# A change to a kernel

A Trainium2 kernel in Tile for eight cores. Each change is traced through the code before it is run; then its result is given, and at the end why.

## The inputs

From the reference program:

~~~python
D_MODEL = 1024
BATCH = 1
SEQ = 1024
DEPTH = 1
MEM_LEN = 256
NORM_EPS = 1e-5
D_FF = 2816
SSD_WIDTH = D_MODEL // 2
DIFF_WIDTH = D_MODEL - SSD_WIDTH
SSD_HEAD_DIM = 64
SSD_HEADS = SSD_WIDTH // SSD_HEAD_DIM
SSD_GROUPS = 2
SSD_STATE = 128
SSD_CONV = 5
SSD_CHUNK = 128
SSD_CONV_DIM = SSD_WIDTH + 2 * SSD_GROUPS * SSD_STATE
DIFF_HEADS = 4
DIFF_HEAD_DIM = DIFF_WIDTH // (2 * DIFF_HEADS)
DIFF_V_DIM = 2 * DIFF_HEAD_DIM
ROPE_THETA = 500000.0
ROPE_DIM = DIFF_HEAD_DIM // 4
Q_BLOCK = 128
XATTN_HEADS = 4
XATTN_HEAD_DIM = D_MODEL // XATTN_HEADS
IN_SSD = SSD_WIDTH + SSD_CONV_DIM + 2 * SSD_HEADS
IN_DIFF = 3 * DIFF_WIDTH
D_IN_PROJ = IN_SSD + IN_DIFF
kernel_name = "hybrid_ssd_diffattn_macaron_encoder"
~~~

The reference program's inputs, by name, type and shape, before any split over the cores:

~~~text
x: bfloat16 [1, 1024, 1024]
mem: bfloat16 [1, 256, 1024]
ffn1_norm_g: bfloat16 [1, 1024]
ffn1_w_gate: bfloat16 [1, 1024, 2816]
ffn1_w_up: bfloat16 [1, 1024, 2816]
ffn1_w_down: bfloat16 [1, 2816, 1024]
mix_norm_g: bfloat16 [1, 1024]
w_in: bfloat16 [1, 1024, 3088]
conv_w: bfloat16 [1, 5, 1024]
conv_b: bfloat16 [1, 1024]
dt_bias_fwd: bfloat16 [1, 8]
dt_bias_bwd: bfloat16 [1, 8]
A_log_fwd: bfloat16 [1, 8]
A_log_bwd: bfloat16 [1, 8]
D_skip: bfloat16 [1, 8]
ssd_norm_g: bfloat16 [1, 512]
lambda_q1: bfloat16 [1, 64]
lambda_k1: bfloat16 [1, 64]
lambda_q2: bfloat16 [1, 64]
lambda_k2: bfloat16 [1, 64]
diff_subln_g: bfloat16 [1, 128]
w_out: bfloat16 [1, 1024, 1024]
xattn_norm_g: bfloat16 [1, 1024]
mem_norm_g: bfloat16 [1, 1024]
xattn_w_q: bfloat16 [1, 1024, 1024]
xattn_w_kv: bfloat16 [1, 1024, 2048]
xattn_w_o: bfloat16 [1, 1024, 1024]
ffn2_norm_g: bfloat16 [1, 1024]
ffn2_w_gate: bfloat16 [1, 1024, 2816]
ffn2_w_up: bfloat16 [1, 1024, 2816]
ffn2_w_down: bfloat16 [1, 2816, 1024]
final_norm_g: bfloat16 [1024]
~~~

## The kernel

This version passes the check below. Parts that the changes do not touch are left out, as marked.

~~~python
import math
import numpy as np
import ml_dtypes
import concourse.bass as bass
import concourse.tile as tile
from concourse import libnrt, mybir
BF = mybir.dt.bfloat16
F32 = mybir.dt.float32
HF = mybir.dt.float16
AF = mybir.ActivationFunctionType
OP = mybir.AluOpType
AX = mybir.AxisListType
GROUPS = [list(range(8))]
EPS = 1e-5
DBG = None
def input_shard_spec():
    pair = ("core_a", "core_b")
    return {
        "x": (None, pair, None),
        "ffn1_w_gate": (None, None, "hbm"),
        "ffn1_w_up": (None, None, "hbm"),
        "ffn1_w_down": (None, "hbm", None),
        "ffn2_w_gate": (None, None, "hbm"),
        "ffn2_w_up": (None, None, "hbm"),
        "ffn2_w_down": (None, "hbm", None),
        "xattn_w_q": (None, "hbm", pair),
        "xattn_w_o": (None, pair, "hbm"),
    }
def _bf(a):
    return np.asarray(a, dtype=np.float32).astype(ml_dtypes.bfloat16)
def _tables():
    i = np.arange(128)
    row, col = i[:, None], i[None, :]
    mats = [row == col, row <= col, row >= col, row > col, row < col]
    for k in (0, 1, 3, 4):
        mats.append(0.5 * (row == col + k - 2))
    mats.append((row % 16) == col)
    cb = np.concatenate([m.astype(np.float32) for m in mats], axis=1)
    inv = 1.0 / (500000.0 ** (np.arange(0, 16, 2, dtype=np.float32) / np.float32(16)))
    ang = np.arange(1024, dtype=np.float32)[:, None] * inv[None, :].astype(np.float32)
    c, s = np.cos(ang), np.sin(ang)
    rope = np.concatenate([c, c, -s, s], axis=1).astype(np.float32)
    halo = np.zeros((8, 33, 2, 128), np.float32)
    halo[:, 32, 0, :] = 1
    for r in range(8):
        if r > 0:
            halo[r, 2 * (r - 1), 0, 0] = 1
            halo[r, 2 * (r - 1) + 1, 0, 1] = 1
            halo[r, 2 * (r - 1) + 1, 1, 0] = 1
        if r < 7:
            halo[r, 16 + 2 * (r + 1), 0, 127] = 1
            halo[r, 16 + 2 * (r + 1), 1, 126] = 1
            halo[r, 16 + 2 * (r + 1) + 1, 1, 127] = 1
    e = np.arange(8)
    cc = np.zeros((128, 16 + 16 + 256 + 16), np.float32)
    cp = i // 16
    cc[:, 0:8] = cp[:, None] < e[None, :]
    cc[:, 8:16] = cp[:, None] > e[None, :]
    cc[:, 16:32] = (i % 16)[:, None] == np.arange(16)[None, :]
    cc[0:8, 32:160] = e[:, None] > cp[None, :]
    cc[0:8, 160:288] = e[:, None] < cp[None, :]
    cc[0:8, 288:296] = e[:, None] < e[None, :]
    cc[0:8, 296:304] = e[:, None] > e[None, :]
    return cb, rope, halo, cc
def kernel(tc, ins, outs):
    nc = tc.nc
    V, A, P, T, S = nc.vector, nc.scalar, nc.gpsimd, nc.tensor, nc.sync
    cb_np, rope_np, halo_np, cc_np = _tables()
    cb_d = nc.inline_tensor(cb_np.astype(np.float16), name="cb_tab")
    rope_d = nc.inline_tensor(rope_np, name="rope_tab")
    halo_d = nc.inline_tensor((0.5 * halo_np).reshape(264, 256).astype(np.float16), name="halo_tab")
    cc_d = nc.inline_tensor(cc_np, name="cc_tab")
    pid = nc.sync.partition_id()
    par = pid % 2
    hx = pid // 2
    import contextlib
    es = contextlib.ExitStack()
    with es:
        cst = es.enter_context(tc.tile_pool(name="cst", bufs=1))
        wdp = es.enter_context(tc.tile_pool(name="wdp", bufs=1))
        ring = es.enter_context(tc.tile_pool(name="ring", bufs=6))
        t4p = es.enter_context(tc.tile_pool(name="t4p", bufs=1))
        xfp = es.enter_context(tc.tile_pool(name="xfp", bufs=2))
        t2p = es.enter_context(tc.tile_pool(name="t2p", bufs=10))
        t10p = es.enter_context(tc.tile_pool(name="t10p", bufs=1))
        smp = es.enter_context(tc.tile_pool(name="smp", bufs=16))
        dgp = es.enter_context(tc.tile_pool(name="dgp", bufs=5))
        pp1 = es.enter_context(tc.psum_pool(name="pp1", bufs=4))
        pp2 = es.enter_context(tc.psum_pool(name="pp2", bufs=2))
        def t2(shape, dt=HF, name="t2"):
            return t2p.tile(shape, dt, name=name, tag="t2")
        def sm(w, name="sm"):
            return smp.tile([128, w], F32, name=name, tag="sm")
        def p1(shape, dt=F32, name="p1"):
            return pp1.tile(shape, dt, name=name, tag="p1")
        def p2(shape, dt=F32, name="p2"):
            return pp2.tile(shape, dt, name=name, tag="p2")
        kv_all = cst.tile([128, 8, 1024], HF, name="kv_all")
        m_all = cst.tile([128, 8, 1024], HF, name="m_all")
        n_all = cst.tile([128, 8, 1024], HF, name="n_all")
        part1 = cst.tile([128, 1024], HF, name="part1")
        halo = cst.tile([33, 2, 1024], HF, name="halo")
        sx = cst.tile([128, 1024], HF, name="sx")
        prev = cst.tile([128, 1024], HF, name="prev")
        tots = cst.tile([8, 16], F32, name="tots")
        part2 = part1
        loads = []
        SYNC = mybir.DependencyInfo(mybir.DependencyClass.Sync, mybir.DependencyReason.DATA)
        def after(inst, dep):
            tc.add_manual_dep(inst.ins, dep.ins.name, SYNC, reason="load order")
        def ld(out, in_, gate=None, lag=4):
            d = S.dma_start(out=out, in_=in_)
            if len(loads) >= lag:
                after(d, loads[-lag])
            if gate is not None:
                after(d, gate)
            loads.append(d)
            return d
        cb = cst.tile([128, 10, 128], HF, name="cb")
        x_own = t2([128, 1024], BF, "x_own")
        x_par = t2([128, 1024], BF, "x_par")
        grow1 = cst.tile([8, 128], BF, name="grow1")
        gu_s = [ins[f"ffn1_w_{k}"][0].rearrange("(t p) f -> p t f", p=128) for k in ("gate", "up")]
        gu0 = ring.tile([128, 8, 2, 256], BF, name="gu", tag="ring")
        ld(gu0[:, 0:4, 0, :], gu_s[0][:, 0:4, 0:256])
        S.dma_start(out=x_own[:], in_=ins["x"][0, bass.ds(par * 128, 128), :])
        S.dma_start(out=x_par[:], in_=ins["x"][0, bass.ds(128 - par * 128, 128), :])
        A.dma_start(out=cb[:, 0, :], in_=cb_d[:, 0:128])
        convr = n_all[0:1, 0:5, :].bitcast(BF)
        A.dma_start(out=convr, in_=ins["conv_w"][0:1, :, :])
        A.dma_start(out=halo[32:33, 0, :].bitcast(BF), in_=ins["conv_b"][:, :])
        A.dma_start(out=grow1[:], in_=ins["ffn1_norm_g"][0].rearrange("(r p) -> r p", p=128))
        ident = cb[:, 0, :]
        Tle, Tge, Ggt, Glt = (cb[:, i, :] for i in (1, 2, 3, 4))
        ones = cst.tile([128, 128], HF, name="ones")
        V.memset(ones[:], 1.0)
        mhalf = cst.tile([128, 4], F32, name="mhalf")
        V.memset(mhalf[:], -0.5)
        rmul = cst.tile([128, 3], F32, name="rmul")
        for i, v in enumerate((32.0, 4.0, 16.0)):
            V.memset(rmul[:, i:i + 1], v)
        dummy = cst.tile([128, 4], F32, name="dummy")
        A.activation(out=dummy[:, 0:1], in_=mhalf[:, 0:1], func=AF.Silu)
        identb = cst.tile([128, 128], BF, name="identb")
        V.tensor_copy(out=identb[:], in_=ident)
        convw = cst.tile([128, 5, 1024], BF, name="convw")
        P.partition_broadcast(convw[:], convr)
        V.memset(halo[32:33, 1, :], 0.0)
        A.activation(out=halo[32:33, 0, :], in_=halo[32:33, 0, :].bitcast(BF), func=AF.Copy)
        gcol = cst.tile([128, 45], F32, name="gcol")
        gps1 = p1([128, 8], BF, name="gps1")
        T.transpose(gps1[:], grow1[:], identb[0:8, 0:8])
        V.tensor_copy(out=gcol[:, 0:8], in_=gps1[:])
        ET = mybir.EngineType
        msched = contextlib.ExitStack()
        msched.enter_context(tc.manual_schedule(engines={ET.PE, ET.DVE, ET.Activation, ET.Pool}))
        def rstd_of(ssq, n, w, name="rstd"):
            r = sm(w, name)
            V.tensor_scalar(out=r[:], in0=ssq, scalar1=n * EPS, scalar2=None, op0=OP.add)
            P.tensor_tensor(out=r[:], in0=r[:], in1=mhalf[:, 0:w], op=OP.pow)
            return r
        def diag_of(r, mul, name="diag"):
            d = dgp.tile([128, 128], HF, name=name, tag="diag")
            V.tensor_scalar(out=d[:], in0=ident, scalar1=r, scalar2=mul, op0=OP.mult, op1=OP.mult)
            return d
        def sumsq(src):
            acc = sm(2, "acc")
            junk = t2([128, 1024], BF, "junk")
            A.activation(out=junk[:, 0:512], in_=src[:, 0:512], func=AF.Square, accum_out=acc[:, 0:1])
            V.scalar_tensor_tensor(out=junk[:, 512:1024], in0=src[:, 512:1024], scalar=1.0, in1=src[:, 512:1024],
                                   op0=OP.mult, op1=OP.mult, accum_out=acc[:, 1:2])
            r = sm(1, "rstd")
            V.scalar_tensor_tensor(out=r[:], in0=acc[:, 0:1], scalar=1024 * EPS, in1=acc[:, 1:2], op0=OP.add, op1=OP.add)
            P.tensor_tensor(out=r[:], in0=r[:], in1=mhalf[:, 0:1], op=OP.pow)
            return r
        hs2 = [slice(0, 512), slice(512, 1024)]
        def fold_half(xb, goff, dst, j):
            ps = p1([128, 4, 128], HF, name="nT")
            for b in range(4):
                kt = 4 * j + b
                T.transpose(ps[:, b, :], xb[:, kt * 128:(kt + 1) * 128], ident)
            V.tensor_tensor(out=dst[:, 4 * j:4 * j + 4, :], in0=ps[:],
                            in1=gcol[:, goff + 4 * j:goff + 4 * j + 4].unsqueeze(2).broadcast_to([128, 4, 128]), op=OP.mult)
        def fold_sq(xb, acc, j):
            junk = t2([128, 512], BF, "junk")
            A.activation(out=junk[:], in_=xb[:, hs2[j]], func=AF.Square, accum_out=acc[:, j:j + 1])
        def fold_rs(acc):
            r = sm(1, "rstd")
            V.scalar_tensor_tensor(out=r[:], in0=acc[:, 0:1], scalar=1024 * EPS, in1=acc[:, 1:2], op0=OP.add, op1=OP.add)
            P.tensor_tensor(out=r[:], in0=r[:], in1=mhalf[:, 0:1], op=OP.pow)
            rs = sm(3, "rs3")
            P.tensor_tensor(out=rs[:], in0=r[:, 0:1].broadcast_to([128, 3]), in1=rmul[:], op=OP.mult)
            return rs
        def send_to(cc, dst_of, src, sem_of, target_of, gather=None):
            for arm in tc.SwitchCoreId([mybir.EngineType.Pool], n=128):
                r = arm.logical % 8
                base = arm.logical - r
                dp = libnrt.logical_to_physical_core_id(base + target_of(r), 0)
                if gather is None or r != 0:
                    pa = libnrt.PhysicalAddress.from_phys(dp, node_id=0)
                    mask = libnrt.get_dma_mask_from_physical(int(arm) % 128, dp)
                    cc.remote_dma(dst_of(r), src, remote_sem=sem_of(r), pid=pa.pnc, routing_id=pa.rid, dma_engine_mask=mask)
                else:
                    for q in range(1, 8):
                        n = bin(libnrt.get_dma_mask_from_physical(libnrt.logical_to_physical_core_id(base + q, 0), dp)).count("1")
                        cc.wait_inc(sem_of(q), n, acquire=[gather(q)])
        def load_gu(nm, c):
            a = c * 256
            w = 128 if c == 5 else 256
            t = gu0 if nm == "ffn1" and c == 0 else ring.tile([128, 8, 2, 256], BF, name="gu", tag="ring")
            for i, k in enumerate(("gate", "up")):
                src = ins[f"{nm}_w_{k}"][0].rearrange("(t p) f -> p t f", p=128)
                for q in range(2):
                    if nm == "ffn1" and c + i + q == 0:
                        continue
                    ld(t[:, 4 * q:4 * q + 4, i, 0:w], src[:, 4 * q:4 * q + 4, a:a + w], lag=8 if nm == "ffn1" else 4)
            return t
        def load_wd(nm, wd, gate=None):
            src = ins[f"{nm}_w_down"][0].rearrange("(t p) m -> p t m", p=128)
            for a in range(0, 11, 2):
                b = min(a + 2, 11)
                ld(wd[:, a:b, :], src[:, a:b, :], gate=gate, lag=8 if nm == "ffn1" else 4)
        rsb = cst.tile([128, 2, 128], HF, name="rsb")
        def row_of(r):
            ps = p1([128, 128], name="row")
            T.matmul(ps[:], ones[:], diag_of(r, 32.0)[:], start=True, stop=True)
            return ps
        def ffn(gu, wd, cc, sems, part, xres, fin, early, mid_at, hook=lambda k: None, mid=lambda: None, half=None):
            act = t10p.tile([128, 11, 256], HF, name="act", tag="t10")
            prev_ft = []
            def mm(ps, ft, a, b, lo=0, hi=8):
                w = gu[ft // 2]
                o = (ft % 2) * 128
                for i in range(2):
                    for kt in range(lo, hi):
                        T.matmul(ps[:, i, a * 128:b * 128], w[:, kt, i, o:o + 128], hT[:, a:b, kt, :], start=kt == 0, stop=kt == 7)
            def product():
                if prev_ft:
                    ft, sg, gus = prev_ft.pop()
                    V.tensor_tensor(out=act[:, ft, :], in0=sg[:], in1=gus[:, 1, :], op=OP.mult)
            def finish(ps, ft):
                gus = t2([128, 2, 256], HF, "gus")
                V.tensor_tensor(out=gus[:], in0=ps[:], in1=rsb[:].rearrange("p a b -> p (a b)").unsqueeze(1).broadcast_to([128, 2, 256]), op=OP.mult)
                sg = t2([128, 256], HF, "sg")
                A.activation(out=sg[:], in_=gus[:, 0, :], func=AF.Silu)
                product()
                prev_ft.append((ft, sg, gus))
                hook(ft)
            first = []
            if half is not None:
                for lo in (0, 4):
                    for ft in range(early):
                        if lo == 0:
                            first.append(p2([128, 2, 512], name="gups")[:, :, 0:256])
                        mm(first[ft], ft, 0, 1, lo, lo + 4)
                    if lo == 0:
                        half()
                mid()
            for ft in range(early if half is None else 0):
                ps = p1([128, 2, 256], name="gups")
                mm(ps, ft, 0, 1)
                first.append(ps)
                if ft == mid_at and half is None:
                    mid()
            for ft in range(early):
                mm(first[ft], ft, 1, 2)
                if ft + 100 == mid_at:
                    mid()
                finish(first[ft], ft)
            for ft in range(early, 11):
                ps = p1([128, 2, 256], name="gups")
                mm(ps, ft, 0, 2)
                finish(ps, ft)
            product()
            def down(tk, hf, mid=None):
                h = hs2[hf]
                ps = p1([128, 512], name="down")
                for ft in range(11):
                    if ft == 5 and mid is not None:
                        mid()
                    T.matmul(ps[:], act[:, ft, tk * 128:(tk + 1) * 128], wd[:, ft, h], start=ft == 0, stop=ft == 10)
                return ps
            snd = t2([128, 1024], HF, "snd")
            hook("pre")
            for hf in range(2):
                h = hs2[hf]
                ps = down(1, hf)
                A.activation(out=snd[:, h], in_=ps[:], func=AF.Copy, scale=0.5)
                send_to(cc, lambda r: part[:, h], snd[:, h], lambda r: sems[hf], lambda r: r ^ 1)
                cc.wait_inc(sems[hf], 16, acquire=[part[:, h]])
            xr = xfp.tile([128, 1024], F32, name="xr", tag="xf")
            def xadd(hf):
                V.tensor_tensor(out=xr[:, hs2[hf]], in0=xres[:, hs2[hf]], in1=part[:, hs2[hf]], op=OP.add)
            fin(lambda hf, mid=None: down(0, hf, mid), xadd, xr)
        hT = cst.tile([128, 2, 8, 128], HF, name="hT")
        gb = lambda o, n: gcol[:, o:o + n].unsqueeze(2).broadcast_to([128, n, 128])
        xps = []
        for i, xt in enumerate((x_own, x_par)):
            for j in range(2):
                ps = p1([128, 4, 128], BF, name="xT")
                for b in range(4):
                    kt = 4 * j + b
                    T.transpose(ps[:, b, :], xt[:, kt * 128:(kt + 1) * 128], identb[:])
                xps.append(ps)
        for q in (0, 2, 3):
            V.tensor_tensor(out=hT[:, q // 2, 4 * (q % 2):4 * (q % 2) + 4, :], in0=xps[q][:], in1=gb(4 * (q % 2), 4), op=OP.mult)
        for b in range(4):
            A.activation(out=hT[:, 0, 4 + b, :], in_=xps[1][:, b, :], func=AF.Copy, scale=gcol[:, 4 + b:5 + b])
        acc4 = sm(4, "acc4")
        r2 = sm(2, "r2")
        for i, xt in enumerate((x_own, x_par)):
            junk = t2([128, 1024], BF, "junk")
            A.activation(out=junk[:, 0:512], in_=xt[:, 0:512], func=AF.Square, accum_out=acc4[:, i:i + 1])
            V.scalar_tensor_tensor(out=junk[:, 512:1024], in0=xt[:, 512:1024], scalar=1.0, in1=xt[:, 512:1024],
                                   op0=OP.mult, op1=OP.mult, accum_out=acc4[:, 2 + i:3 + i])
        V.scalar_tensor_tensor(out=r2[:], in0=acc4[:, 0:2], scalar=1024 * EPS, in1=acc4[:, 2:4], op0=OP.add, op1=OP.add)
        pow0 = P.tensor_tensor(out=r2[:], in0=r2[:], in1=mhalf[:, 0:2], op=OP.pow)
        gu1 = [load_gu("ffn1", c) for c in range(6)]
        wd1 = wdp.tile([128, 11, 1024], BF, name="wd", tag="wd")
        load_wd("ffn1", wd1)
        with tc.issue_after(pow0.ins):
            grow = cst.tile([37, 128], BF, name="grow")
            gsrc = [("mix_norm_g", 0, 8), ("xattn_norm_g", 8, 8), ("mem_norm_g", 16, 8),
                    ("ffn2_norm_g", 24, 8), ("ssd_norm_g", 32, 4), ("diff_subln_g", 36, 1)]
            for nm, o, n in gsrc:
                P.dma_start(out=grow[o:o + n, :], in_=ins[nm][0].rearrange("(r p) -> r p", p=128))
            pv16 = cst.tile([128, 40], BF, name="pv16")
            for nm, o, n in (("dt_bias_fwd", 0, 8), ("dt_bias_bwd", 8, 8), ("A_log_fwd", 16, 8), ("A_log_bwd", 24, 8), ("D_skip", 32, 8)):
                P.dma_start(out=pv16[:, o:o + n], in_=ins[nm][0].partition_broadcast(128))
            lams = cst.tile([128, 4, 64], BF, name="lams")
            for i, nm in enumerate(("lambda_q1", "lambda_k1", "lambda_q2", "lambda_k2")):
                P.dma_start(out=lams[:, i, :], in_=ins[nm][0].partition_broadcast(128))
        rope = cst.tile([128, 32], F32, name="rope")
        hsel = cst.tile([33, 2, 128], HF, name="hsel")
        cct = cst.tile([128, 304], F32, name="cct")
        hident = cst.tile([128, 128], HF, name="hident")
        V.tensor_scalar(out=hident[:], in0=ident, scalar1=0.5, scalar2=None, op0=OP.mult)
        cc1 = tc.collective(replica_groups=GROUPS, shared_outs=[t[:] for t in (
            part1, kv_all, m_all, n_all, sx, prev, tots)] + [halo[0:32]], sems=10)
        with cc1 as cc:
            s_part, s_part2, s_kv, s_m, s_n, s_hp, s_hn, s_sx, s_pv, s_tot = cc.sems
            win = ins["w_in"][0].rearrange("(t p) c -> p t c", p=128)
            wdt = cst.tile([128, 8, 16], BF, name="wdt")
            def load_win(c0, n=512, **kw):
                t = ring.tile([128, 8, n], BF, name="win", tag="ring")
                for q in range(4):
                    ld(t[:, 2 * q:2 * q + 2, :], win[:, 2 * q:2 * q + 2, c0:c0 + n], **kw)
                return t
            ld(cb[:, 1:10, :], cb_d[:, 128:1280].rearrange("p (a b) -> p a b", b=128))
            ld(rope[:], rope_d[bass.ds(pid * 128, 128), :])
            memb = [t2([128, 1024], BF, "mem%d" % i) for i in range(2)]
            for i in range(2):
                ld(memb[i][:], ins["mem"][0, i * 128:(i + 1) * 128, :])
            w_k = load_win(2064)
            w_v = load_win(2576)
            ld(wdt[:], win[:, :, 1536:1552])
            w_bc = load_win(1024)
            w_x = load_win(512)
            ld(hsel[:], halo_d[bass.ds(pid * 33, 33), :].rearrange("p (a b) -> p a b", b=128))
            ld(cct[:], cc_d[:, :])
            w_q = load_win(1552)
            def load_late(halo_gate):
                wkv_s = ins["xattn_w_kv"][0].rearrange("(t p) c -> p t c", p=128)
                xin = ring.tile([128, 2, 1024], BF, name="xin", tag="ring")
                wxq = xin[:, 0, :].rearrange("p (a b) -> p a b", a=4)
                ld(wxq, ins["xattn_w_q"][0].rearrange("(t p) c -> p t c", p=128), gate=halo_gate, lag=2)
                wxo = xin[:, 1, :].rearrange("p (a b) -> p a b", a=2)
                ld(wxo, ins["xattn_w_o"][0].rearrange("(t p) c -> p t c", p=128), lag=2)
                wkv = ring.tile([128, 8, 2, 256], BF, name="wkv", tag="ring")
                for i in range(2):
                    for q in range(2):
                        ld(wkv[:, 4 * q:4 * q + 4, i, :], wkv_s[:, 4 * q:4 * q + 4, bass.ds(hx * 256 + i * 1024, 256)], lag=2)
                wout_s = ins["w_out"][0].rearrange("(t p) m -> p t m", p=128)
                wout = []
                for i in range(2):
                    t = ring.tile([128, 4, 1024], BF, name="wout", tag="ring")
                    for q in range(4):
                        ld(t[:, q, :], wout_s[:, 4 * i + q, :], lag=2)
                    wout.append(t)
                return wkv, wxq, wxo, wout
            memT = cst.tile([128, 8, 256], HF, name="memT")
            md = {}
            def hook(k):
                if k == "pre":
                    A.activation(out=dummy[:, 1:2], in_=mhalf[:, 0:1], func=AF.Exp)
                    gps = p1([128, 37], BF, name="gps")
                    T.transpose(gps[:], grow[:], identb[0:37, 0:37])
                    V.tensor_copy(out=gcol[:, 8:45], in_=gps[:])
                    rr = [sumsq(memb[i]) for i in range(2)]
                    for i in range(2):
                        md[i] = diag_of(rr[i][:, 0:1], 32.0)
            def mem_T(i):
                ps = p2([128, 8, 128], name="mT")
                for kt in range(8):
                    T.matmul(ps[:, kt, :], memb[i][:, kt * 128:(kt + 1) * 128], md[i][:], start=True, stop=True)
                return ps
            def mem_G(i, ps):
                V.tensor_tensor(out=memT[:, :, i * 128:(i + 1) * 128], in0=ps[:],
                                in1=gcol[:, 24:32].unsqueeze(2).broadcast_to([128, 8, 128]), op=OP.mult)
            h2 = t4p.tile([128, 8, 128], HF, name="h2", tag="t4")
            xb1 = t2([128, 1024], HF, "xb")
            acc1 = sm(2, "acc")
            x1 = xfp.tile([128, 1024], F32, name="x1", tag="xf")
            held = {}
            def fin1(down, xadd, xr):
                def half(hf, ps, out):
                    V.scalar_tensor_tensor(out=out[:, hs2[hf]], in0=ps[:], scalar=0.5, in1=xr[:, hs2[hf]], op0=OP.mult, op1=OP.add)
                xadd(0)
                d0 = down(0)
                half(0, d0, xb1)
                xadd(1)
                d1 = down(1, lambda: fold_half(xb1, 8, h2, 0))
                fold_sq(xb1, acc1, 0)
                half(1, d1, xb1)
                psk = p1([128, 512], name="projk")
                for kt in range(4):
                    T.matmul(psk[:], h2[:, kt, :], w_k[:, kt, :], start=kt == 0, stop=False)
                fold_half(xb1, 8, h2, 1)
                fold_sq(xb1, acc1, 1)
                held["mem"] = [mem_T(0), mem_T(1)]
                held["rs"] = fold_rs(acc1)
                for kt in range(4, 8):
                    T.matmul(psk[:], h2[:, kt, :], w_k[:, kt, :], start=False, stop=kt == 7)
                for hf, d in enumerate((d0, d1)):
                    half(hf, d, x1)
                mem_G(0, held["mem"][0])
                held["psk"] = psk[:]
            def rows1():
                ps = [row_of(r2[:, i:i + 1]) for i in range(2)]
                A.activation(out=rsb[:, 0, :], in_=ps[0][:], func=AF.Copy)
                V.tensor_copy(out=rsb[:, 1, :], in_=ps[1][:])
            ffn(gu1, wd1, cc, (s_part, s_part2), part1, x_own, fin1, 2, 100, hook, rows1)
            if DBG: DBG("x1", x1)
            mx = wdp.tile([128, 11, 1024], HF, name="mx", tag="wd")
            xs = mx[:, 0, :]
            E2 = [mx[:, 1 + d, :].rearrange("p (g h l) -> p g h l", g=2, h=4) for d in range(2)]
            xdt = mx[:, 3, :].rearrange("p (d f) -> p d f", d=2)
            xsD = mx[:, 4, 0:512]
            BCT = mx[:, 4, 512:1024].rearrange("p (a b) -> p a b", a=4)
            sz = mx[:, 5, 0:512]
            qT = mx[:, 5, 512:1024].rearrange("p (a b) -> p a b", a=4)
            xdd = mx[:, 6, :].rearrange("p (g d f) -> p g d f", g=2, d=2)
            st = mx[:, 7, :]
            ua2 = [mx[:, 8 + d, :].rearrange("p (h l) -> p h l", h=8) for d in range(2)]
            cbm2 = [mx[:, 10, 256 * d:256 * d + 256].rearrange("p (g l) -> p g l", g=2) for d in range(2)]
            yb = mx[:, 10, 512:1024]
            pvs = mx[:, 7, :]
            aexp = sm(16, "aexp")
            dtf = sm(16, "dtf")
            ab = cst.tile([128, 16], HF, name="ab")
            coef = cst.tile([128, 48], HF, name="coef")
            tot = cst.tile([1, 16], F32, name="tot")
            dec = cst.tile([128, 32], F32, name="dec")
            rt = cst.tile([8, 2, 8, 8], F32, name="rt")
            we = cst.tile([128, 2, 8, 8], HF, name="we")
            WI = cst.tile([128, 16, 8, 16], HF, name="WI")
            nlam = cst.tile([128, 1], F32, name="nlam")
            ymT = cst.tile([128, 8, 128], HF, name="ymT")
            ob = cst.tile([128, 4, 128], HF, name="ob")
            yd = xfp.tile([128, 512], F32, name="yd", tag="xf")
            xw = t10p.tile([128, 5, 1024], HF, name="xw", tag="t10")
            kvT = xw[:, 2, :].rearrange("p (i e f) -> p i e f", i=2, e=2)
            wqT = xw[:, 3, :].rearrange("p (e d f) -> p e d f", e=2, d=4)
            m_mine = xw[:, 4, :].rearrange("p (a b) -> p a b", a=4)
            n_mine = xw[:, 0, :].rearrange("p (a b) -> p a b", a=2)
            def bc3(c, n):
                return c.unsqueeze(2).broadcast_to([c.shape[0], c.shape[1], n])
            def proj(w, n=512, ps=None):
                if ps is None:
                    ps = p1([128, n], name="proj")[:]
                for kt in range(8):
                    T.matmul(ps, h2[:, kt, :], w[:, kt, 0:n], start=kt == 0, stop=kt == 7)
                return ps
            def rotate(ps, scale):
                qx = t2([128, 512], HF, "qx")
                A.activation(out=qx[:], in_=ps, func=AF.Copy, scale=scale)
                v = ps.rearrange("p (g d) -> p g d", d=64)
                m = t2([128, 2, 8, 16], F32, "ropem")
                C = rope[:, 0:16].unsqueeze(1).broadcast_to([128, 8, 16])
                V.scalar_tensor_tensor(out=m[:, 0], in0=v[:, :, 0:16], scalar=scale, in1=C, op0=OP.mult, op1=OP.mult)
                for a, b in ((0, 8), (8, 0)):
                    V.scalar_tensor_tensor(out=m[:, 1, :, a:a + 8], in0=v[:, :, b:b + 8], scalar=scale,
                                           in1=rope[:, 16 + a:24 + a].unsqueeze(1).broadcast_to([128, 8, 8]),
                                           op0=OP.mult, op1=OP.mult)
                V.tensor_tensor(out=qx[:].rearrange("p (g d) -> p g d", d=64)[:, :, 0:16], in0=m[:, 0], in1=m[:, 1], op=OP.add)
                return qx
            def transp4(src, name):
                ps = p1([128, 4, 128], HF, name=name)
                for i in range(4):
                    T.transpose(ps[:, i, :], src[:, i * 128:(i + 1) * 128], ident)
                return ps
            def transp4(src, name):
                ps = p1([128, 4, 128], HF, name=name)
                for i in range(4):
                    T.transpose(ps[:, i, :], src[:, i * 128:(i + 1) * 128], ident)
                return ps
            ossq = sm(4, "ossq")
            Pt, Dt, At = {}, {}, {}
            def sc_mm(h, t):
                ps = p2([128, 2, 512], name="sc")
                for j in range(2):
                    T.matmul(ps[:, j, :], qT[t * 64:(t + 1) * 64, h, :],
                             kv_all[t * 64:(t + 1) * 64, 4 * j:4 * j + 4, h * 128:(h + 1) * 128], start=True, stop=True)
                Pt[h, t] = ps
            def sc_max(h, t):
                nm = sm(1, "nm")
                V.tensor_reduce(out=nm[:], in_=Pt[h, t][:].rearrange("p a b -> p (a b)"), axis=AX.X, op=OP.max, negate=True)
                Pt[h, t] = (Pt[h, t], nm)
            def sc_exp(h, t):
                ps, nm = Pt[h, t]
                pr = t2([128, 1024], HF, "pr")
                su = sm(1, "su")
                A.activation(out=pr[:], in_=ps[:].rearrange("p a b -> p (a b)"), func=AF.Exp, bias=nm[:], accum_out=su[:])
                Pt[h, t] = (pr, su)
            def scores(h, t):
                sc_mm(h, t)
                sc_max(h, t)
                sc_exp(h, t)
            def soft(h):
                for t in range(2):
                    rsm = sm(1, "rsm")
                    V.reciprocal(out=rsm[:], in_=Pt[h, t][1][:])
                    dg = dgp.tile([128, 128], HF, name="dg", tag="diag")
                    V.tensor_scalar(out=dg[:], in0=ident, scalar1=rsm[:], scalar2=1.0 if t == 0 else nlam[:], op0=OP.mult, op1=OP.mult)
                    Dt[h, t] = dg
            def amat(h, mid=lambda: None, big=False):
                aT = t2([128, 8, 128], HF, "aT")
                if big:
                    two = p2([128, 2, 4, 128], name="pa2")
                    pas = [two[:, 0], two[:, 1]]
                else:
                    pas = [p1([128, 4, 128], name="pa") for _ in range(2)]
                for j in range(2):
# ... lines 534 to 539 left out
                V.tensor_copy(out=aT[:, 0:4, :], in_=pas[0][:])
                A.activation(out=aT[:, 4:8, :], in_=pas[1][:], func=AF.Copy)
                At[h] = aT
            def value(h):
                po = p1([128, 128], name="po")
                for r in range(8):
                    T.matmul(po[:], At[h][:, r, :], kv_all[:, r, 512 + h * 128:640 + h * 128], start=r == 0, stop=r == 7)
                oj = t2([128, 128], BF, "oj")
                A.activation(out=oj[:], in_=po[:], func=AF.Square, accum_out=ossq[:, h:h + 1])
                A.activation(out=ob[:, h, :], in_=po[:], func=AF.Copy)
            def decay(d):
                for g in range(2):
                    pe = p1([128, 512], name="pe")
                    T.matmul(pe[:], (Ggt, Glt)[d], ua2[d][:, 4 * g:4 * g + 4, :], start=True, stop=True)
                    A.activation(out=E2[d][:, g].rearrange("p h l -> p (h l)"), in_=pe[:], func=AF.Exp)
            def decay_m(d, eng):
                eng.tensor_tensor(out=E2[d], in0=E2[d], in1=cbm2[d].unsqueeze(2).broadcast_to([128, 2, 4, 128]), op=OP.mult)
            def conv_n(hf, mid=lambda: None):
                h = hs2[hf]
                pcv = p1([128, 512], name="pcv")
                for j, k in enumerate((0, 1, 3, 4)):
                    T.matmul(pcv[:], cb[:, 5 + j, :], xw[:, k, h], start=j == 0, stop=False)
                    if j == 2:
                        mid()
                T.matmul(pcv[:], hident[:], xw[:, 2, h], start=False, stop=False)
                return pcv
            def conv_h(hf, pcv):
                for j in range(2):
                    T.matmul(pcv[:], hsel[:, j, :], halo[:, j, hs2[hf]], start=False, stop=j == 1)
                tb = t2([128, 512], HF, "tb")
                A.activation(out=tb[:], in_=pcv[:], func=AF.Tanh)
                V.scalar_tensor_tensor(out=xs[:, hs2[hf]], in0=tb[:], scalar=1.0, in1=pcv[:], op0=OP.add, op1=OP.mult)
            def combine():
                for g in range(2):
# ... lines 574 to 579 left out
                    if g == 0:
                        A.activation(out=pvs[:, 0:512], in_=pcm[:], func=AF.Copy)
                    else:
                        V.tensor_copy(out=pvs[:, 512:1024], in_=pcm[:])
                inc = cc.remote_dma_broadcast_einops(prev[:], pvs, remote_sem=s_pv, rearrange="R (S n) f -> S (R n) f", sizes={"n": 16})
                cc.wait_inc(s_pv, inc, acquire=[prev[:]])
            def pre_kv(i):
                ps = p1([128, 2, 256], name="pkv")
                for e in range(2):
                    for kt in range(8):
                        T.matmul(ps[:, e, :], wkv[:, kt, i, e * 128:(e + 1) * 128], memT[:, kt, :], start=kt == 0, stop=kt == 7)
                return lambda: A.activation(out=kvT[:, i], in_=ps[:], func=AF.Copy)
            def pre_wq():
                ps = p1([128, 2, 4, 128], BF, name="pwq")
                for e in range(2):
                    for d in range(4):
                        T.transpose(ps[:, e, d, :], wxq[:, d, e * 128:(e + 1) * 128], identb[:])
                A.activation(out=wqT, in_=ps[:], func=AF.Copy)
            def pre_m():
                for dd in range(2):
                    ps = p1([128, 2, 256], name="pm")
                    for d in range(2):
                        for e in range(2):
                            T.matmul(ps[:, d, :], wqT[:, e, 2 * dd + d, :], kvT[:, 0, e, :], start=e == 0, stop=e == 1)
                    A.activation(out=m_mine[:, 2 * dd:2 * dd + 2, :], in_=ps[:], func=AF.Copy)
                inc = cc.remote_dma_broadcast_einops(m_all[:], m_mine.rearrange("p a b -> p (a b)"), remote_sem=s_m, repeat="R p f -> S p R f")
                cc.wait_inc(s_m, inc, acquire=[m_all[:]])
            def pre_n():
                for kt in range(2):
                    ps = p1([128, 512], name="pn")
                    for e in range(2):
                        T.matmul(ps[:], kvT[:, 1, e, kt * 128:(kt + 1) * 128], wxo[:, e, :], start=e == 0, stop=e == 1)
                    A.activation(out=n_mine[:, kt, :], in_=ps[:], func=AF.Copy)
                inc = cc.remote_dma_broadcast_einops(n_all[:], n_mine.rearrange("p a b -> p (a b)"), remote_sem=s_n, repeat="R p f -> S p R f")
                cc.wait_inc(s_n, inc, acquire=[n_all[:]])
            if True:
                rs2 = held["rs"]
# ... lines 617 to 622 left out
                pkt = transp4(kx, "kT")
                A.activation(out=kv_mine[:, 512:1024], in_=psv, func=AF.Copy, scale=rsA)
                kvg = V.tensor_copy(out=kv_mine[:, 0:512].rearrange("p (h k) -> p h k", h=4), in_=pkt[:])
                inc = cc.remote_dma_broadcast_einops(kv_all[:], kv_mine[:], remote_sem=s_kv, repeat="R p f -> S p R f")
# ... lines 627 to 638 left out
                ps = proj(w_bc)
                A.activation(out=xbc[:, 512:1024], in_=ps, func=AF.Copy, scale=rsA)
                mem_G(1, held["mem"][1])
                V.scalar_tensor_tensor(out=dtf[:], in0=u[:], scalar=0.0, in1=lg[:], op0=OP.max, op1=OP.add)
# ... lines 643 to 652 left out
                ps = proj(w_x)
                A.activation(out=xbc[:, 0:512], in_=ps, func=AF.Copy, scale=rsA)
                pcu = p1([128, 48], name="pcu")
                for i, (l, a0) in enumerate(((Ggt, 0), (Glt, 8), (Tle, 0), (Tge, 8))):
                    T.matmul(pcu[:, 8 * i:8 * i + 8], l, ab[:, a0:a0 + 8], start=True, stop=True)
                T.matmul(pcu[0:1, 32:48], ones[:, 0:1], ab[:], start=True, stop=True)
                def taps(k, hf):
                    V.tensor_tensor(out=xw[:, k:k + 2, hs2[hf]], in0=xbc[:, hs2[hf]].unsqueeze(1).broadcast_to([128, 2, 512]),
                                    in1=convw[:, k:k + 2, hs2[hf]], op=OP.mult)
                taps(0, 1)
                taps(3, 1)
# ... lines 664 to 667 left out
                taps(0, 0)
                inc = cc.remote_dma_broadcast_einops(halo[0:16], xw[126:128, 0:2, :], remote_sem=s_hp, repeat="R p k c -> S (R p) k c")
                cc.wait_inc(s_hp, inc, acquire=[halo[0:16]])
                taps(3, 0)
                inc = cc.remote_dma_broadcast_einops(halo[16:32], xw[0:2, 3:5, :], remote_sem=s_hn, repeat="R p k c -> S (R p) k c")
                cc.wait_inc(s_hn, inc, acquire=[halo[16:32]])
                hg = V.tensor_tensor(out=xw[:, 2, :], in0=xbc[:], in1=convw[:, 2, :], op=OP.mult)
                wkv, wxq, wxo, wout = load_late(hg)
                for d, tri in enumerate((Tle, Tge)):
# ... lines 677 to 689 left out
                def first_scores():
                    sc_mm(0, 0)
                    sc_max(0, 0)
                    sc_exp(0, 0)
                    sc_mm(0, 1)
                    sc_max(0, 1)
                pc0 = conv_n(0, first_scores)
                def wi(d):
                    P.tensor_tensor(out=WI[:, 8 * d:8 * d + 8].rearrange("p a c n -> p (a c) n"),
                                    in0=bc3(we[:, d].rearrange("p h c -> p (h c)"), 16),
                                    in1=cb[:, 9, 0:16].unsqueeze(1).broadcast_to([128, 64, 16]), op=OP.mult)
                def xd(eng, d):
                    eng.tensor_tensor(out=xdd[:, :, d, :].rearrange("p g (h q) -> p g h q", q=64),
                                      in0=xs[:, 0:512].rearrange("p (g h q) -> p g h q", g=2, q=64),
                                      in1=coef[:, 16 + 8 * d:24 + 8 * d].rearrange("p (g h) -> p g h", g=2).unsqueeze(3).broadcast_to([128, 2, 4, 64]),
                                      op=OP.mult)
# ... lines 706 to 727 left out
                for g in range(2):
                    pst = p1([128, 512], name="pst")
                    T.matmul(pst[:], xs[:, 512 + g * 128:640 + g * 128], xdd[:, g].rearrange("p d f -> p (d f)"), start=True, stop=True)
                    if g == 0:
                        A.activation(out=st[:, 0:512], in_=pst[:], func=AF.Copy)
                    else:
                        V.tensor_copy(out=st[:, 512:1024], in_=pst[:])
# ... lines 735 to 756 left out
                def third():
                    sc_exp(2, 1)
                    sc_mm(3, 0)
# ... lines 760 to 820 left out
                x2 = xfp.tile([128, 1024], F32, name="x2", tag="xf")
                xb2 = t2([128, 1024], HF, "xb")
                acc2 = sm(2, "acc")
                h3 = t4p.tile([128, 8, 128], HF, name="h3", tag="t4")
# ... lines 825 to 827 left out
                def wo(hf, lo, hi):
                    for n in range(lo, hi):
                        kt = order[n]
                        T.matmul(pso[hf], ymT[:, kt, :], wout[kt // 4][:, kt % 4, hs2[hf]], start=n == 0, stop=n == 7)
# ... lines 832 to 837 left out
                def sc3(hp, lo):
                    for kt in range(lo, lo + 4):
                        T.matmul(psc[hp][:].rearrange("p a b -> p (a b)"), h3[:, kt, :],
                                 mv[:, 2 * hp:2 * hp + 2, kt // 4, (kt % 4) * 256:(kt % 4) * 256 + 256], start=kt == 0, stop=kt == 7)
                def x2_half(hf):
                    V.tensor_tensor(out=xb2[:, hs2[hf]], in0=pso[hf], in1=x1[:, hs2[hf]], op=OP.add)
                    fold_sq(xb2, acc2, hf)
# ... lines 845 to 858 left out
        with tc.collective(replica_groups=GROUPS, shared_outs=[kv_all[:], hT[:, 1], rsb[:, 1], part2[:]], sems=12) as cc:
# ... lines 860 to 862 left out
            gfin = cst.tile([128, 1024], BF, name="gfin")
            ld(gfin[:], ins["final_norm_g"][:].partition_broadcast(128), lag=2)
            xm = sm(4, "xm")
            xsum = sm(4, "xsum")
# ... lines 867 to 878 left out
            for hp in range(2):
# ... lines 880 to 887 left out
                if hp == 0:
                    A.activation(out=pT[:, 0:4, :], in_=ps[:], func=AF.Copy)
                else:
                    V.tensor_copy(out=pT[:, 4:8, :], in_=ps[:])
# ... lines 892 to 895 left out
            def px(hf, lo, hi):
                for j in range(lo, hi):
                    T.matmul(pxo[hf][:], pT[:, j, :], n_all[:, 2 * (j // 2) + hf, (j % 2) * 512:(j % 2) * 512 + 512], start=j == 0, stop=j == 7)
            def x3_half(hf):
                V.tensor_tensor(out=xb3[:, hs2[hf]], in0=pxo[hf][:], in1=x2[:, hs2[hf]], op=OP.add)
                fold_sq(xb3, acc3, hf)
            def h4_half(hf):
                fold_half(xb3, 32, hT[:, 0], hf)
                send_to(cc, lambda r: hT[:, 1, 4 * hf:4 * hf + 4, :].rearrange("p a b -> p (a b)"),
                        hT[:, 0, 4 * hf:4 * hf + 4, :].rearrange("p a b -> p (a b)"), lambda r: (s_h0, s_h1)[hf], lambda r: r ^ 1)
                cc.wait_inc((s_h0, s_h1)[hf], 16, acquire=[hT[:, 1, 4 * hf:4 * hf + 4, :]])
# ... lines 907 to 912 left out
            x3 = xfp.tile([128, 1024], F32, name="x3", tag="xf")
# ... lines 914 to 917 left out
            wd2 = wdp.tile([128, 11, 1024], BF, name="wd", tag="wd")
            r3 = sm(1, "rstd")
            def rows2():
                V.scalar_tensor_tensor(out=r3[:], in0=acc3[:, 0:1], scalar=1024 * EPS, in1=acc3[:, 1:2], op0=OP.add, op1=OP.add)
                P.tensor_tensor(out=r3[:], in0=r3[:], in1=mhalf[:, 0:1], op=OP.pow)
                ps = row_of(r3[:, 0:1])
                A.activation(out=rsb[:, 0, :], in_=ps[:], func=AF.Copy)
                send_to(cc, lambda r: rsb[:, 1, :], rsb[:, 0, :], lambda r: s_rs, lambda r: r ^ 1)
                cc.wait_inc(s_rs, 16, acquire=[rsb[:, 1]])
                for hf in range(2):
                    V.tensor_tensor(out=x3[:, hs2[hf]], in0=pxo[hf][:], in1=x2[:, hs2[hf]], op=OP.add)
                gate = V.tensor_scalar(out=gfin[:], in0=gfin[:], scalar1=32.0, scalar2=None, op0=OP.mult)
                if DBG: DBG("x3", x3)
                load_wd("ffn2", wd2, gate)
            def fin2(down, xadd, x4):
                xr = x4
                def half(hf, ps):
                    V.scalar_tensor_tensor(out=x4[:, hs2[hf]], in0=ps[:], scalar=0.5, in1=xr[:, hs2[hf]], op0=OP.mult, op1=OP.add)
# ... lines 936 to 948 left out
                if DBG: DBG("x4", x4)
                A.activation(out=of[:, 0:512], in_=x4g[:], func=AF.Copy, scale=rf[:])
                V.scalar_tensor_tensor(out=of[:, 512:1024], in0=x4[:, 512:1024], scalar=rf[:, 0:1], in1=gfin[:, 512:1024], op0=OP.mult, op1=OP.mult)
            ffn(gu2, wd2, cc, (s_p2, s_p3), part2, x3, fin2, 2, 0, mid=rows2, half=lambda: h4_half(1))
# ... lines 953 to 958 left out
~~~

## The check

Each version is built for the chip and then run in the instruction-level simulator with its race detector on. The run must end, and the outputs must be finite and agree with the reference within bounds. A version can fail by a data race, a semaphore race, a deadlock, NaN or inf, wrong values, a read of memory that it has not written, or a refusal by the build. The simulator fills memory that was never written with NaN and refuses most reads of bytes that still belong to an earlier tile. Tile gives a tile its slot at its first write; tiles of one tag take their slots in the order in which the code first writes them, while other ready work may be reordered; a deadlock over slots is found when the kernel is built.

## Change 1, to the kernel above

~~~diff
--- before.py
+++ after.py
@@ -126,8 +126,7 @@
         S.dma_start(out=x_own[:], in_=ins["x"][0, bass.ds(par * 128, 128), :])
         S.dma_start(out=x_par[:], in_=ins["x"][0, bass.ds(128 - par * 128, 128), :])
         A.dma_start(out=cb[:, 0, :], in_=cb_d[:, 0:128])
-        convr = n_all[0:1, 0:5, :].bitcast(BF)
-        A.dma_start(out=convr, in_=ins["conv_w"][0:1, :, :])
+        V.memset(halo[32:33, 1, :], 0.0)
         A.dma_start(out=halo[32:33, 0, :].bitcast(BF), in_=ins["conv_b"][:, :])
         A.dma_start(out=grow1[:], in_=ins["ffn1_norm_g"][0].rearrange("(r p) -> r p", p=128))
         ident = cb[:, 0, :]
@@ -144,9 +143,6 @@
         identb = cst.tile([128, 128], BF, name="identb")
         V.tensor_copy(out=identb[:], in_=ident)
         convw = cst.tile([128, 5, 1024], BF, name="convw")
-        P.partition_broadcast(convw[:], convr)
-        V.memset(halo[32:33, 1, :], 0.0)
-        A.activation(out=halo[32:33, 0, :], in_=halo[32:33, 0, :].bitcast(BF), func=AF.Copy)
         gcol = cst.tile([128, 45], F32, name="gcol")
         gps1 = p1([128, 8], BF, name="gps1")
         T.transpose(gps1[:], grow1[:], identb[0:8, 0:8])
@@ -330,6 +326,9 @@
             lams = cst.tile([128, 4, 64], BF, name="lams")
             for i, nm in enumerate(("lambda_q1", "lambda_k1", "lambda_q2", "lambda_k2")):
                 P.dma_start(out=lams[:, i, :], in_=ins[nm][0].partition_broadcast(128))
+            P.dma_start(out=convw[0:1], in_=ins["conv_w"][0:1, :, :])
+        P.partition_broadcast(convw[:], convw[0:1])
+        A.activation(out=halo[32:33, 0, :], in_=halo[32:33, 0, :].bitcast(BF), func=AF.Copy)
         rope = cst.tile([128, 32], F32, name="rope")
         hsel = cst.tile([33, 2, 128], HF, name="hsel")
         cct = cst.tile([128, 304], F32, name="cct")
~~~

### Trace

1. Hunks, in order.
   - Hunk 1 drops `convr`, a view of `n_all[0:1, 0:5, :]`, with its ACT-queue DMA, and puts `V.memset(halo[32:33, 1, :], 0.0)` in that place.
   - Hunk 2 drops the broadcast from `convr`, the old memset, and the ACT conversion of `halo[32:33, 0, :]`.
   - Hunk 3 adds a Pool DMA into `convw[0:1]` inside `issue_after`, then `P.partition_broadcast(convw[:], convw[0:1])` and the ACT conversion. No pool tag, PSUM bank or explicit semaphore changes.

2. The memset moves ahead of `A.dma_start(out=halo[32:33, 0, :].bitcast(BF), ...)`. Do the two writes meet? A row of `halo` is 2 x 1024 x 2 = 4096 bytes. The DMA fills bytes 0 to 2047 of partition 32 and the memset fills 2048 to 4095. They are disjoint, so either order is right. The tile still exists before the write: `halo = cst.tile([33, 2, 1024], HF, ...)` stands well above.

3. Every use of the removed name must be gone. `convr` was written by one DMA and read by one broadcast, and both go in the diff. `n_all` now has no early writer. Its printed reads are in `px`, after `pre_n` broadcasts into it and `cc.wait_inc(s_n, inc, acquire=[n_all[:]])`. The staging write supplied no bytes those reads need, and removing it leaves peers' writes into `n_all` with one fewer local access to be ordered against.

4. Operand check for the new DMA. The destination `convw[0:1]` is [1, 5, 1024] of BF. The source `ins["conv_w"][0:1, :, :]` formerly filled the [1, 5, 1024] BF view, so shape and dtype agree and no cast occurs. A Pool-issued DMA is software-generated, which the DMA page of the Trainium skill permits for plain copies. The row is 10240 bytes in SBUF; PSUM is not involved.

5. Does the broadcast read `convw[0:1]` before the DMA lands? Both are on the Pool queue, and issue order there is not completion. The DMA page says the ordering available is the completion semaphore. Here Tile tracks the write to partition 0 followed by a read of the same tile, and emits that wait; the broadcast starts once all 16 increments have come. Uninitialised partitions 1 to 127 are outputs only.

6. Input and output overlap on partition 0: is that harmful? The value written to partition 0, element k, is the value already there: convw[0, 0, 0] replaces itself, likewise convw[0, 2, 512] and convw[0, 4, 1023]. If cores run at different speeds, the write to partition 0 still leaves equal bytes, so a late read gets the same number. The Trainium skill does not say whether this instruction forbids overlap, and no printed line shows a check on it. This remains a small build risk.

7. Could Pool block for ever? The order under `manual_schedule` is `pow0`, the small DMAs, the conv_w DMA, the broadcast, then later the collective sends. `pow0` needs `acc4` from ACT and DVE, computed before it. The conv_w DMA has a NoSync edge to `pow0`, which precedes it in code. The broadcast waits on that DMA alone, and the DMA reads an input in DRAM. No edge returns from `cc1` or from an engine waiting on Pool, so the cycle question has no return path: Pool only starts its sends later.

8. ACT order. The conversion now follows the four `A.activation(out=hT[:, 0, 4 + b, :], ...)` calls and the Square calls. It reads `halo[32:33, 0, :]` as BF and writes HF over the same 2-byte slots, one element in place. Its DMA wait is independent of anything later on ACT. The reader is `conv_h`, `T.matmul(pcv[:], hsel[:, j, :], halo[:, j, hs2[hf]], ...)`, far below. Rows 0 to 31 belong to the collective through `halo[0:32]`; row 32 is outside it.

9. Readers of `convw`: the first is `taps(0, 1)` on DVE, reading `convw[:, 0:2, 512:1024]`; then `taps(3, 1)`, `taps(0, 0)`, `taps(3, 0)`, and `hg` with `convw[:, 2, :]`. All follow the broadcast in code, so Tile gives a DVE wait on Pool. No printed line rewrites `convw`. Space is unchanged, since both tiles already existed.

10. Weighing: nothing traced leaves an unordered or unwritten read. The riskiest access is the in-place `P.partition_broadcast(convw[:], convw[0:1])`; the tracked dependency on the conv_w DMA orders it, and rewriting row 0 with itself keeps the values. The forecast is a pass, with a refusal over the overlap as the leftover doubt.

Verdict before the run: it passes the check (chance of passing: 89 in 100).

### Result

The version passed the check.

## Why change 1 passed

A near version read memory that it had not written, or went out of bounds:

~~~text
concourse.bass_interp.WorkerFailure: Worker process crashed during simulation: 1 (exit code 1), 3 (exit code 1), 4 (exit code 1), 5 (exit code 1), 6 (exit code 1), 7 (exit code 1), 8 (exit code 1)
Worker 1 raised RuntimeError: Attempt to read data for sbuf tensor halo_133 (id: 10) accessed memory that's uninitialized
(The other workers' errors are in this exception's `raised`, and on stderr.)
~~~

From that version to this one:

~~~diff
--- before.py
+++ after.py
@@ -128,5 +128,4 @@
         A.dma_start(out=cb[:, 0, :], in_=cb_d[:, 0:128])
         V.memset(halo[32:33, 1, :], 0.0)
-        P.tensor_copy(out=halo[32:33, 0, :], in_=halo[32:33, 0, :].bitcast(BF))
         A.dma_start(out=halo[32:33, 0, :].bitcast(BF), in_=ins["conv_b"][:, :])
         A.dma_start(out=grow1[:], in_=ins["ffn1_norm_g"][0].rearrange("(r p) -> r p", p=128))
@@ -330,4 +329,5 @@
             P.dma_start(out=convw[0:1], in_=ins["conv_w"][0:1, :, :])
         P.partition_broadcast(convw[:], convw[0:1])
+        A.activation(out=halo[32:33, 0, :], in_=halo[32:33, 0, :].bitcast(BF), func=AF.Copy)
         rope = cst.tile([128, 32], F32, name="rope")
         hsel = cst.tile([33, 2, 128], HF, name="hsel")
~~~

The likeliest place to break was the bias row of `halo`, whose conversion reads the bytes it rewrites. Here `A.dma_start(out=halo[32:33, 0, :].bitcast(BF), in_=ins["conv_b"][:, :])` comes first in the code and the `A.activation` on the same row comes later. Tile therefore records a read after a write and makes the conversion wait for the DMA. That the later program line depends on the earlier one is the deciding rule, and it comes from Tile's dependency tracking.

The near version placed `P.tensor_copy(out=halo[32:33, 0, :], in_=halo[32:33, 0, :].bitcast(BF))` above the DMA, where nothing had written those bytes; the memset fills only `halo[32:33, 1, :]`. Its message names `halo_133` as read while uninitialised. It does not name the instruction, but the repair only takes out that copy and adds a conversion after the DMA, which cannot cure an earlier read, so the copy is the reader. No conversion followed the DMA there either, so `conv_h` would have read bfloat16 bits as float16 (not run).

The weights are ordered in the same way: the DMA into `convw[0:1]` precedes `P.partition_broadcast(convw[:], convw[0:1])`, and `taps` comes later. The broadcast writes row 0 with its own values.

The trace in hindsight. The forecast was right. Step 8 decided it for the row that failed in the near version: "Its DMA wait is independent of anything later on ACT" rests on the DMA standing above the conversion, though the step does not spell out that order. Steps 5 and 6 close the broadcast, which step 10 ranked as the riskier access. The pass settles the doubt left by steps 6 and 10: the build accepts the overlapping broadcast, and the simulated result is within bounds. How the instruction treats the overlap on a chip is not run. Step 9 speaks only of printed lines.

To carry over. When an in-place conversion is moved relative to the DMA that fills its bytes, check that the DMA stands above it in the code, since in straight code, outside loops, Tile's dependency tracking makes a read wait only for a write traced before it.
